# Spreading the second gate's ada row products over the down-projection steps, paced by NoSync edges to the matmuls

A Trainium2 kernel in Tile, reviewed for correctness before it was run.

## The reference

~~~python
import jax
import jax.numpy as jnp
from jax import lax
import numpy as np
D_MODEL = 2048
BATCH = 1
SEQ = 512
DEPTH = 1
D_MIX = D_MODEL
D_RWKV = D_MIX // 2
RWKV_HEAD = 64
RWKV_HEADS = D_RWKV // RWKV_HEAD
D_POOL = D_MIX - D_RWKV
POOL_WINDOWS = (2, 4, 8, 16)
N_POOL_GROUPS = len(POOL_WINDOWS)
POOL_GROUP = D_POOL // N_POOL_GROUPS
DECAY_LORA = max(32, int(round(1.8 * D_RWKV ** 0.5 / 32)) * 32)
AAA_LORA = max(32, int(round(1.8 * D_RWKV ** 0.5 / 32)) * 32)
GATE_LORA = max(32, int(round(0.6 * D_RWKV ** 0.8 / 32)) * 32)
RWKV_SPLITS = (D_RWKV, 2 * D_RWKV, 3 * D_RWKV, 3 * D_RWKV + DECAY_LORA, 3 * D_RWKV + DECAY_LORA + AAA_LORA)
N_RWKV_COLS = 3 * D_RWKV + DECAY_LORA + AAA_LORA + GATE_LORA
D_IN = N_RWKV_COLS + D_POOL
D_FF = ((8 * D_MODEL // 3 + 255) // 256) * 256
CONV_WIDTH = 3
N_MOD = 6
RMS_EPS = 1e-6
GN_EPS = 64e-5
L2_EPS = 1e-12
kernel_name = 'hymba_rwkv7_pool_convffn_adaln'
def _rmsnorm(x, g):
    xf = x.astype(jnp.float32)
    y = xf * lax.rsqrt(jnp.mean(xf * xf, axis=-1, keepdims=True) + RMS_EPS)
    return (y * g.astype(jnp.float32)).astype(x.dtype)
def _token_shift(z):
    return jnp.pad(z, ((0, 0), (1, 0), (0, 0)))[:, :-1]
def _wkv7_scan(r, w, k, v, a, b):
    B, T, H, N = r.shape
    def step(S, inp):
        r_t, w_t, k_t, v_t, a_t, b_t = inp
        sa = jnp.einsum('bhvk,bhk->bhv', S, a_t)
        S = S * w_t[:, :, None, :] + sa[..., None] * b_t[:, :, None, :] + v_t[..., None] * k_t[:, :, None, :]
        y = jnp.einsum('bhvk,bhk->bhv', S, r_t)
        return S, y
    xs = (jnp.moveaxis(r, 1, 0), jnp.moveaxis(w, 1, 0), jnp.moveaxis(k, 1, 0),
          jnp.moveaxis(v, 1, 0), jnp.moveaxis(a, 1, 0), jnp.moveaxis(b, 1, 0))
    S0 = jnp.zeros((B, H, N, N), jnp.float32)
    _, ys = lax.scan(step, S0, xs)
    return jnp.moveaxis(ys, 0, 1)
def _rwkv7_mixer(p, mu, w0, w2, a0, a2, g2, k_k, k_a, r_k, ln_w, ln_b):
    B, T, _ = p.shape
    f32 = jnp.float32
    p = p + mu * (_token_shift(p) - p)
    r, k, v, xw, xa, xg = jnp.split(p, list(RWKV_SPLITS), axis=-1)
    w = -jax.nn.softplus(-(w0 + jnp.tanh(xw) @ w2)) - 0.5
    a = jax.nn.sigmoid(a0 + xa @ a2)
    g = jax.nn.sigmoid(xg) @ g2
    def heads(z):
        return z.reshape(B, T, RWKV_HEADS, RWKV_HEAD)
    kk = heads(k * k_k).astype(f32)
    kk = kk / jnp.maximum(jnp.sqrt(jnp.sum(kk * kk, axis=-1, keepdims=True)), L2_EPS)
    k = k * (1.0 + (a - 1.0) * k_a)
    r_h, k_h, v_h, a_h = heads(r), heads(k), heads(v), heads(a)
    decay = jnp.exp(-jnp.exp(heads(w).astype(f32)))
    y = _wkv7_scan(r_h.astype(f32), decay, k_h.astype(f32), v_h.astype(f32),
                   -kk, kk * a_h.astype(f32))
    mean = jnp.mean(y, axis=-1, keepdims=True)
    var = jnp.mean(jnp.square(y - mean), axis=-1, keepdims=True)
    y = ((y - mean) * lax.rsqrt(var + GN_EPS)).reshape(B, T, D_RWKV)
    y = (y * ln_w.astype(f32) + ln_b.astype(f32)).astype(p.dtype)
    bonus = jnp.sum(r_h * k_h * r_k, axis=-1, keepdims=True) * v_h
    return (y + bonus.reshape(B, T, D_RWKV)) * g
def _pool_mixer(u, pool_w, pool_b, pool_scale):
    B, T, _ = u.shape
    uf = u.astype(jnp.float32).reshape(B, T, N_POOL_GROUPS, POOL_GROUP)
    cs = jnp.cumsum(uf, axis=1)
    pos = jnp.arange(1, T + 1, dtype=jnp.float32)
    outs = []
    for gi, win in enumerate(POOL_WINDOWS):
        c_g = cs[:, :, gi]
        lag = jnp.pad(c_g, ((0, 0), (win, 0), (0, 0)))[:, :T]
        mean = (c_g - lag) / jnp.minimum(pos, win)[None, :, None]
        outs.append(mean - uf[:, :, gi])
    z = jnp.stack(outs, axis=2).astype(u.dtype)
    z = jnp.einsum('btgc,gcd->btgd', z, pool_w) + pool_b
    return z.reshape(B, T, D_POOL) * pool_scale
def _conv_ffn(h, w_up, conv_w, conv_b, w_down):
    T = h.shape[1]
    u = h @ w_up
    up = jnp.pad(u, ((0, 0), (CONV_WIDTH - 1, 0), (0, 0)))
    y = conv_b
    for j in range(CONV_WIDTH):
        y = y + conv_w[j] * up[:, j:j + T]
    val, gate = jnp.split(y, 2, axis=-1)
    return (jax.nn.silu(gate) * val) @ w_down
def setup_inputs(seed: int = 0) -> dict:
    key = jax.random.key(seed)
    ks = jax.random.split(key, 27)
    L = DEPTH
    def nrm(k, shape, scale):
        return jax.random.normal(k, shape, jnp.float32) * scale
    ratio = jnp.arange(D_RWKV, dtype=jnp.float32) / (D_RWKV - 1)
    w0 = (-7.0 + 5.0 * ratio ** 0.85 + 0.5)[None, :] + nrm(ks[5], (L, D_RWKV), 0.1)
    return {
        'x': nrm(ks[0], (BATCH, SEQ, D_MODEL), 1.0),
        'c': nrm(ks[1], (BATCH, D_MODEL), 1.0),
        'w_ada': nrm(ks[2], (L, D_MODEL, N_MOD * D_MODEL), D_MODEL ** -0.5),
        'b_ada': nrm(ks[3], (L, N_MOD * D_MODEL), 0.01),
        'norm1_g': 1.0 + nrm(ks[4], (L, D_MODEL), 0.05),
        'w_in': nrm(ks[6], (L, D_MODEL, D_IN), D_MODEL ** -0.5),
        'mu_shift': jax.random.uniform(ks[7], (L, N_RWKV_COLS), jnp.float32),
        'w0': w0,
        'w2': nrm(ks[8], (L, DECAY_LORA, D_RWKV), 0.5 * DECAY_LORA ** -0.5),
        'a0': nrm(ks[9], (L, D_RWKV), 0.1),
        'a2': nrm(ks[10], (L, AAA_LORA, D_RWKV), AAA_LORA ** -0.5),
        'g2': nrm(ks[11], (L, GATE_LORA, D_RWKV), GATE_LORA ** -0.5),
        'k_k': 0.85 + nrm(ks[12], (L, D_RWKV), 0.05),
        'k_a': 1.0 + nrm(ks[13], (L, D_RWKV), 0.05),
        'r_k': nrm(ks[14], (L, RWKV_HEADS, RWKV_HEAD), 0.1),
        'ln_x_w': 1.0 + nrm(ks[15], (L, D_RWKV), 0.05),
        'ln_x_b': nrm(ks[16], (L, D_RWKV), 0.01),
        'pool_w': nrm(ks[17], (L, N_POOL_GROUPS, POOL_GROUP, POOL_GROUP), POOL_GROUP ** -0.5),
        'pool_b': nrm(ks[18], (L, N_POOL_GROUPS, POOL_GROUP), 0.01),
        'pool_scale': 1.0 + nrm(ks[19], (L, D_POOL), 0.05),
        'w_out': nrm(ks[20], (L, D_MIX, D_MODEL), D_MIX ** -0.5),
        'norm2_g': 1.0 + nrm(ks[21], (L, D_MODEL), 0.05),
        'w_up': nrm(ks[22], (L, D_MODEL, 2 * D_FF), D_MODEL ** -0.5),
        'conv_w': nrm(ks[23], (L, CONV_WIDTH, 2 * D_FF), CONV_WIDTH ** -0.5),
        'conv_b': nrm(ks[24], (L, 2 * D_FF), 0.01),
        'w_down': nrm(ks[25], (L, D_FF, D_MODEL), D_FF ** -0.5),
        'norm_f_g': 1.0 + nrm(ks[26], (D_MODEL,), 0.05),
    }
def reference(x, c, w_ada, b_ada, norm1_g, w_in, mu_shift, w0, w2, a0, a2, g2,
              k_k, k_a, r_k, ln_x_w, ln_x_b, pool_w, pool_b, pool_scale, w_out,
              norm2_g, w_up, conv_w, conv_b, w_down, norm_f_g):
    c_act = jax.nn.silu(c)
    for l in range(DEPTH):
        mod = c_act @ w_ada[l] + b_ada[l]
        sh1, sc1, gt1, sh2, sc2, gt2 = jnp.split(mod[:, None, :], N_MOD, axis=-1)
        h = _rmsnorm(x, norm1_g[l]) * (1.0 + sc1) + sh1
        p = h @ w_in[l]
        y_rwkv = _rwkv7_mixer(p[..., :N_RWKV_COLS], mu_shift[l], w0[l], w2[l], a0[l], a2[l],
                              g2[l], k_k[l], k_a[l], r_k[l], ln_x_w[l], ln_x_b[l])
        y_pool = _pool_mixer(p[..., N_RWKV_COLS:], pool_w[l], pool_b[l], pool_scale[l])
        mix = jnp.concatenate([y_rwkv, y_pool], axis=-1) @ w_out[l]
        x = x + gt1 * mix
        h = _rmsnorm(x, norm2_g[l]) * (1.0 + sc2) + sh2
        x = x + gt2 * _conv_ffn(h, w_up[l], conv_w[l], conv_b[l], w_down[l])
    return _rmsnorm(x, norm_f_g)
_drawn_inputs = setup_inputs
def setup_inputs(seed=0):
    import zlib
    import numpy as np
    out = dict(_drawn_inputs(seed))
    spreads = {}
    factors = {'b_ada': 3.512,
     'w2': 2.745,
     'a0': 5.366,
     'ln_x_w': 4.883,
     'ln_x_b': 46.041,
     'pool_b': 8.0,
     'pool_scale': 2.686,
     'conv_b': 8.0}
    for name, (base, spread) in spreads.items():
        noise = np.random.default_rng([zlib.crc32(name.encode()), seed]).standard_normal(out[name].shape)
        drawn = base * np.exp(spread * noise) if base else spread * noise
        out[name] = jnp.asarray(drawn.astype(out[name].dtype))
    for name, factor in factors.items():
        out[name] = (out[name] * factor).astype(out[name].dtype)
    return out
~~~

## The kernel before

This version passed the check below.

Parts that the change does not touch are left out, as marked.

~~~python
from contextlib import ExitStack
import numpy as np
import concourse.bass as bass
import concourse.tile as tile
from concourse import mybir
from concourse._compat import with_exitstack
F32 = mybir.dt.float32
F32R = mybir.dt.float32r
BF16 = mybir.dt.bfloat16
AF = mybir.ActivationFunctionType
ALU = mybir.AluOpType
PSUM = bass.MemoryType.PSUM
P = 128
T = 512
D = 2048
KT = D // P
NF = 44
NP = 8
NC = 4
C = 64
NK = T // C
NQ = 4
WC = 512
NW = 10
NB = 8
Q = float(np.exp(-0.5))
WINS = (2, 4, 8, 16)
NORD = 5
NSEV = 26
NPC = 4
DK = 4
COLS = {}
_n = 0
for _name, _w in (
    ("b_ada", 96), ("n1", 16), ("n2", 16), ("nf", 16), ("mu", 27), ("w0", 8), ("a0", 8),
    ("kk", 8), ("ka", 8), ("rk", 8), ("lnw", 8), ("lnb", 8), ("pb", 8), ("psc", 8),
    ("cw", 264), ("cb", 88),
):
    COLS[_name] = _n
    _n += _w
NCOL = _n
POOLS = (3, 1, 2, 0)
WIN_ORDER = ["T0", "T1", "T2", "r0", "k0", "v0", "r1", "k1", "v1"]
for _p in range(2, NP):
    WIN_ORDER += [f"r{_p}", f"k{_p}", f"v{_p}"]
POOL_ORDER = [f"u{2 * _g + _i}" for _g in POOLS for _i in range(2)]
MIX_ORDER = [0, 1, 2, 3] + [8 + 2 * _g + _i for _g in POOLS for _i in range(2)] + [4, 5, 6, 7]
NM = 14
@with_exitstack
def block_kernel(ctx, tc, a, out, stop=None, dbg=None):
    nc = tc.nc
    V, S, G, PE = nc.vector, nc.scalar, nc.gpsimd, nc.tensor
    cp = ctx.enter_context(tc.tile_pool(name="const", bufs=1))
    actp = ctx.enter_context(tc.tile_pool(name="act", bufs=1))
    wp = ctx.enter_context(tc.tile_pool(name="wts", bufs=2))
    vec = cp.tile([P, NCOL], F32, tag="vec", name="vec")
    nc.sync.dma_start(vec, a["vec"][:, :])
    cmat = cp.tile([P, 4, P], F32, tag="cmat", name="cmat")
    nc.sync.dma_start(cmat, a["cmat"][:, :, :])
    ident, bones, cent, ones = (cmat[:, i, :] for i in range(4))
    masks = cp.tile([P, 2, C], F32, tag="masks", name="masks")
    nc.sync.dma_start(masks, a["mask2"][:, :, :])
    mlev = cp.tile([P, 2, 64], F32, tag="mlev", name="mlev")
    nc.sync.dma_start(mlev, a["mlev"][:, :, :])
    scanm = cp.tile([P, 2 * NK, C + 1], BF16, tag="scanm", name="scanm")
    nc.gpsimd.memset(scanm, 1.0)
    nc.gpsimd.memset(scanm[:, :, 0:1], 0.0)
    prec = cp.tile([P, 16], F32, tag="prec", name="prec")
    nc.sync.dma_start(prec, a["prec"][:, :])
    def col(name, i):
        return vec[:, COLS[name] + i : COLS[name] + i + 1]
    def cols(name, lo, hi):
        return vec[:, COLS[name] + lo : COLS[name] + hi]
    eps = cp.tile([P, 3], F32, tag="eps", name="eps")
    nc.gpsimd.memset(eps[:, 0:1], 1e-6)
    nc.gpsimd.memset(eps[:, 1:2], 64e-5)
    nc.gpsimd.memset(eps[:, 2:3], 0.0)
    drv = cp.tile([P, 27 + 8 + 8], F32, tag="drv", name="drv")
    V.tensor_scalar(drv[:, 0:27], cols("mu", 0, 27), -1.0, 1.0, op0=ALU.mult, op1=ALU.add)
    V.tensor_scalar(drv[:, 27:35], cols("ka", 0, 8), -1.0, 1.0, op0=ALU.mult, op1=ALU.add)
    V.tensor_mul(drv[:, 35:43], cols("pb", 0, 8), cols("psc", 0, 8))
    mod = cp.tile([P, 96], F32, tag="mod", name="mod")
    gsc1 = cp.tile([P, KT], F32, tag="gsc1", name="gsc1")
    gsc2 = cp.tile([P, KT], F32, tag="gsc2", name="gsc2")
    b1p = cp.tile([P, KT], F32, tag="b1p", name="b1p")
    V.tensor_scalar_add(b1p, cols("b_ada", 16, 32), 1.0)
    mark = [None, None]
    def split_weights(src, eng=V):
        w = src.shape[-1]
        raw = wp.tile([P, WC], F32, tag="wraw", name="wraw", bufs=4)
        nc.sync.dma_start(raw[:, 0:w], src)
        hi = wp.tile([P, WC], F32R, tag="whi", name="whi", bufs=3)
        mark[0] = S.copy(hi[:, 0:w], raw[:, 0:w]).ins
        lo = wp.tile([P, WC], F32R, tag="wlo", name="wlo", bufs=3)
        mark[1] = eng.tensor_tensor(lo[:, 0:w], raw[:, 0:w], hi[:, 0:w].bitcast(F32), op=ALU.subtract).ins
        return hi, lo
    def mm3(ps, wh, wl, xh, xl, start, stop):
        PE.matmul(ps, wh, xh, start=start, stop=False)
        PE.matmul(ps, wh, xl, start=False, stop=False)
        return PE.matmul(ps, wl, xh, start=False, stop=stop)
    def project(ps, src, acts, start=True, stop=True, engs=(V,)):
        n = len(acts)
        for k0 in range(0, n, WC // P):
            nk = min(WC // P, n - k0)
            wh, wl = split_weights(src[:, k0 * P : (k0 + nk) * P], engs[k0 // 4 % len(engs)])
            for kk in range(nk):
                k = k0 + kk
                sl = slice(kk * P, (kk + 1) * P)
                last = mm3(ps, wh[:, sl], wl[:, sl], *acts[k], start=start and k == 0, stop=stop and k == n - 1)
        return last
    def slots(k, tag="a"):
        return (actp.tile([P, T], F32R, tag=f"{tag}h{k}", name=f"{tag}h{k}"),
                actp.tile([P, T], F32R, tag=f"{tag}l{k}", name=f"{tag}l{k}"))
    def split_act(k, src):
        hi, lo = slots(k)
        S.copy(hi, src)
        V.tensor_tensor(lo, src, hi[:, :].bitcast(F32), op=ALU.subtract)
        return hi, lo
    def modulate(hi, lo, tmp, x, rstd, scale, bias):
        V.scalar_tensor_tensor(tmp, x, scale, rstd, op0=ALU.mult, op1=ALU.mult)
        S.activation(hi, tmp, AF.Identity, bias=bias)
        V.scalar_tensor_tensor(lo, tmp, bias, hi.bitcast(F32), op0=ALU.add, op1=ALU.subtract)
    def rms_stats(ps, acts, start=True, stop=True):
        n = acts.shape[1] // P
        for i in range(n):
            PE.matmul(ps[:, i : i + 1], acts[:, i * P : (i + 1) * P], ones[:, 0:1], start=start, stop=stop)
    def rms_rows(pool, ps, n):
        r = pool.tile([P, NC], F32, tag="rstd", name="rstd", bufs=2)
        S.activation(r[:, 0:n], ps[:, 0:n], AF.Sqrt, bias=eps[:, 0:1], scale=1.0 / D)
        V.reciprocal(r[:, 0:n], r[:, 0:n])
        dg = pool.tile([P, n, P], F32, tag="rdiag", name="rdiag", bufs=1)
        for i in range(n):
            V.tensor_scalar_mul(dg[:, i, :], ident, r[:, i : i + 1])
        return dg
    def rms_bcast(psb, dg, n):
        PE.matmul(psb[:, 0 : n * P], ones, dg[:, 0:n, :], start=True, stop=True)
    cact = tc.dram_tile([1, D], F32, name="cact")
    mixd = [tc.dram_tile([P, T], F32, name=f"mixd{i}") for i in range(16)]
    first = {}
    p0ctx = ExitStack()
    p0 = p0ctx.enter_context(tc.tile_pool(name="p0", bufs=1))
    if True:
        cb = p0.tile([P, D], F32, tag="cb", name="cb")
        nc.sync.dma_start(cb, a["c"][0:1, :].partition_broadcast(P))
        S.activation(cb, cb, AF.Silu)
        nc.sync.dma_start(cact, cb[0:1, :])
        su = {}
        rstd = p0.tile([P, T], F32, tag="rs0", name="rs0")
        ps0ctx = ExitStack()
        ps0 = ps0ctx.enter_context(tc.tile_pool(name="ps0", bufs=1, space=PSUM))
        def pf_bank(i):
            return ps0.tile([P, T], F32, tag=f"pf{i}", name=f"pf{i}")
        def ada_row(j):
            wa = p0.tile([P, D], F32, tag="wa", name="wa", bufs=4)
            nc.sync.dma_start(wa, a["ada1"][j, :, :])
            jk = p0.tile([P, D], BF16, tag="jk", name="jk", bufs=1)
            V.scalar_tensor_tensor(jk, wa, 1.0, cb, op0=ALU.mult, op1=ALU.mult, accum_out=mod[:, j : j + 1])
        def feed(banks, src, k, hl):
            n = len(banks)
            for i0 in range(0, n, WC // P):
                m = min(WC // P, n - i0)
                wh, wl = split_weights(src[k, :, i0 * P : (i0 + m) * P])
                for ii in range(m):
                    sl = slice(ii * P, (ii + 1) * P)
                    mm3(banks[i0 + ii], wh[:, sl], wl[:, sl], *hl, start=k == 0, stop=k == KT - 1)
        pu = [pf_bank(i) for i in range(7)]
        xs, H1 = [], []
        acc = p0.tile([P, T], F32, tag="sacc", name="sacc")
        for k in range(KT):
            if k % 2 == 0:
                xt = p0.tile([P, 2, T], F32, tag=f"x{k // 2}", name=f"x{k // 2}")
                nc.sync.dma_start(xt, a["xT"][:, k : k + 2, :])
                xs += [xt[:, 0, :], xt[:, 1, :]]
            ada_row(16 + k)
            V.scalar_tensor_tensor(gsc1[:, k : k + 1], mod[:, 16 + k : 17 + k], b1p[:, k : k + 1],
                                   col("n1", k), op0=ALU.add, op1=ALU.mult)
            hi, lo = slots(k)
            S.activation(hi, xs[k], AF.Copy, scale=gsc1[:, k : k + 1])
            V.scalar_tensor_tensor(lo, xs[k], gsc1[:, k : k + 1], hi[:, :].bitcast(F32), op0=ALU.mult, op1=ALU.subtract)
            H1.append((hi, lo))
            feed(pu, a["winu"], k, H1[k])
            if k == 0:
                S.activation(acc, xs[k], AF.Square)
            else:
                sq = p0.tile([P, T], F32, tag="sq", name="sq", bufs=2)
# ... lines 186 to 192 left out
        S.copy(rstd, psb)
        pu.append(pf_bank(7))
        project(pu[7], a["winu7"], H1)
        for i in range(8):
            t = p0.tile([P, T], F32, tag="us", name="us", bufs=2)
# ... lines 198 to 202 left out
        H = []
        for k in range(KT):
            ada_row(k)
            V.tensor_add(mod[:, k : k + 1], mod[:, k : k + 1], col("b_ada", k))
            h = p0.tile([P, T], F32, tag="h", name="h", bufs=2)
            hi, lo = slots(k)
            modulate(hi[:, :], lo[:, :], h, xs[k], rstd, gsc1[:, k : k + 1], mod[:, k : k + 1])
            H.append((hi, lo))
            feed(pf, a["win0"], k, H[k])
        p0ctx.close()
        actx = ExitStack()
        ra = actx.enter_context(tc.tile_pool(name="ra", bufs=1, reuse_waits="tile"))
        if True:
            def shift(ps, m, dst):
                S.activation(dst, ps, AF.Copy, scale=drv[:, m : m + 1])
                V.scalar_tensor_tensor(dst[:, 1:T], ps[:, 0 : T - 1], col("mu", m), dst[:, 1:T],
                                       op0=ALU.mult, op1=ALU.add)
            WID = {"EM": 2 * (16 + T), "EP": 2 * (16 + T), "K": 2 * (16 + T)}
            def cell(tag, name):
                return ra.tile([P, WID.get(tag, 2 * T)], F32, tag=tag, name=name)
            def two(t):
                return t[:, 0 : 2 * T].rearrange("p (x t) -> p x t", x=2)
            xwa = ra.tile([P, T], F32, tag="xwa", name="xwa")
# ... lines 226 to 229 left out
            for i in range(2):
# ... lines 231 to 233 left out
                hi = ra.tile([P, T], F32R, tag=f"xgh{i}", name=f"xgh{i}")
                S.copy(hi, t)
                xgh.append(hi)
            xg1h, xg2 = xgh
            xg1l = ra.tile([P, T], F32R, tag="xg1l", name="xg1l")
            V.tensor_tensor(xg1l, xg[:, 0, :], xg1h[:, :].bitcast(F32), op=ALU.subtract)
            V.tensor_tensor(xg2[64:96, :], xg[64:96, 1, :], xg2[64:96, :].bitcast(F32), op=ALU.subtract)
            RKV = ("R", "K", "V")
# ... lines 242 to 245 left out
    def load_pw(gi):
        t = ra.tile([P, 2 * T], F32, tag="war", name="pw", bufs=2)
# ... lines 248 to 252 left out
    def pool(gi):
# ... lines 254 to 266 left out
        z = two(cell("INV", "z"))
        V.scalar_tensor_tensor(z, cur[:, :, 16:], 1.0 / win, upad[:, :, 16:], op0=ALU.mult, op1=ALU.subtract)
        V.tensor_mul(z[:, :, 0:win], cur[:, :, 16 : 16 + win], prec[:, None, 0:win].to_broadcast([P, 2, win]))
        dve = V.tensor_sub(z[:, :, 0:win], z[:, :, 0:win], upad[:, :, 16 : 16 + win])
        mx = two(cell("AL", "mxp"))
# ... lines 272 to 280 left out
    psa = psctx.enter_context(tc.tile_pool(name="psa", bufs=1, space=PSUM, reuse_waits="tile"))
    def mmtile():
        return psa.tile([P, T], F32, tag="mm", name="mm", bufs=2)
    def batch():
        return psa.tile([P, 2, T], F32, tag="bt", name="bt", bufs=2)
    def chain():
        return psa.tile([P, 2, T], F32, tag="ch", name="ch")
# ... lines 288 to 291 left out
    HS = (slice(0, 64), slice(64, 128))
    HEADS = [(x, h) for h in range(2) for x in range(2)]
    TURNS = [(x, h) for x in range(2) for h in range(2)]
# ... lines 295 to 298 left out
    sall = ra.tile([P, 2, NK, C], F32, tag="sall", name="sall")
    G.memset(sall, 0.0)
    cq = [None]
    modq = ra.tile([P, 2, 48], F32, tag="modq", name="modq")
    def ada_rest(n0, n1):
        for n in range(n0, n1):
            kq, j = divmod(n, 48)
            if j == 0:
                cq[0] = ra.tile([P, 2 * T], F32, tag="cq", name="cq")
                nc.sync.dma_start(cq[0], cact[0:1, kq * 2 * T : (kq + 1) * 2 * T].partition_broadcast(P))
            wa = ra.tile([P, 2 * T], F32, tag="war", name="war", bufs=2)
            nc.sync.dma_start(wa, a["ada2"][kq, j, :, :])
            V.scalar_tensor_tensor(wa, wa, 1.0, cq[0], op0=ALU.mult, op1=ALU.mult,
                                   accum_out=modq[:, kq, j : j + 1])
    def slab(t):
        return t[:, 0 : 2 * T].rearrange("p (x c t) -> p x c t", x=2, c=NK)
    def rows(t):
        return t[:, 0 : 2 * T].rearrange("p (s t) -> p s t", t=C)
    def lead(t):
# ... lines 318 to 324 left out
    def front(g, rkv):
        r, k, v = rkv
        lws = []
        for x in range(2):
            lw = ra.tile([P, P], F32, tag="lw", name="lw", bufs=2)
            nc.sync.dma_start(lw, a["lora"][2 * g + x, :, 0, :])
            lws.append(lw)
        def c2(name, x):
            return col(name, 2 * g + x)
# ... lines 334 to 344 left out
        for x in range(2):
            act = S.activation(two(al)[:, x, :], psal[:, x, :], AF.Sigmoid, bias=c2("a0", x))
        with tc.issue_after(act.ins):
            act = S.preload_act_table_set("natural_log_exp_and_others")
        n = 2 * NK * (C + 1)
        V.tensor_tensor_scan(sg[:, 0:n], scanm[:, :, :].rearrange("p c t -> p (c t)"), sg[:, 0:n], 0.0,
                             op0=ALU.mult, op1=ALU.add)
        cs = lead(sg)
        mid = ra.tile([P, 2 * NK, 1], F32, tag="mid", name="mid")
# ... lines 354 to 357 left out
        fdec = ra.tile([P, 2 * NK, 1], F32, tag="fdec", name="fdec", bufs=2)
        with tc.issue_after(act.ins):
            S.activation(ep[:, 0:n], sg[:, 0:n], AF.Exp, scale=-Q)
            S.activation(em[:, 0:n], sg[:, 0:n], AF.Exp, scale=Q)
# ... lines 362 to 367 left out
        V.tensor_scalar_max(flat(inv), wide(psn), 1e-24)
        with tc.issue_after(act.ins):
            S.activation(flat(inv), flat(inv), AF.Ln)
            S.activation(flat(inv), flat(inv), AF.Exp, scale=-0.5)
        for x in range(2):
            norm = V.scalar_tensor_tensor(two(inv)[:, x, :], two(k)[:, x, :], c2("kk", x), two(inv)[:, x, :],
                                          op0=ALU.mult, op1=ALU.mult)
        return (al, ep, em, inv, fdec), norm
    def rest(g, rkv, fr):
# ... lines 377 to 380 left out
        ar = ra.tile([P, 2 * NK, 2, C], F32, tag="ar", name="ar")
        arx = ar[:, :, :, :].rearrange("p (x c) w t -> p x c w t", x=2)
        V.scalar_tensor_tensor(ar[:, :, 0, :], rows(inv), -1.0, lead(ep)[:, :, 0:C], op0=ALU.mult, op1=ALU.mult)
        bt = inv
        V.tensor_mul(flat(bt), flat(inv), flat(al))
        V.tensor_mul(rows(bt), rows(bt), lead(em)[:, :, 1:])
        V.tensor_mul(ar[:, :, 1, :], rows(r), lead(ep)[:, :, 1:])
        def scores(src, t):
            out = ra.tile([P, 2, NK, 2, C], F32, tag=f"s{src}", name=f"s{src}")
            for hh in range(2):
# ... lines 391 to 395 left out
                V.tensor_tensor(out[:, :, 4 * hh : 4 * hh + 4, :, :].rearrange("p x c w t -> p x c (w t)"),
                                ps[:, :, :].rearrange("p x (c u) -> p x c u", c=4),
                                masks[:, :, :].rearrange("p w t -> p (w t)")[:, None, None, :].to_broadcast(
                                    [P, 2, 4, 2 * C]), op=ALU.mult)
            return out
        def by_token(tag, src, mat):
# ... lines 402 to 416 left out
        nl = ra.tile([P, 16, 16], F32, tag="nl", name="nl")
        nc.sync.dma_start(nl, dn[:, :, :, :, :].rearrange("s i j a t -> (s i j) a t"))
        X = cell("X", "X")
# ... lines 420 to 426 left out
        ktv = kt[:, 0 : 2 * NK * (C + 1)].rearrange("p (s t) -> p s t", t=C + 1)
        V.tensor_mul(ktv[:, :, 1:], rows(k2), lead(em)[:, :, 1:])
        for x in range(2):
            V.scalar_tensor_tensor(two(k2)[:, x, :], two(r)[:, x, :], c2("rk", x), two(k2)[:, x, :],
                                   op0=ALU.mult, op1=ALU.mult)
        tb = by_token("TB", bt, ident)
        ktx = ktv.rearrange("p (x c) t -> p x c t", x=2)[:, :, :, 1:]
# ... lines 434 to 441 left out
        sk = ra.tile([P, 2, NK, 2, C], F32, tag="sk", name="sk")
# ... lines 443 to 457 left out
        xyl = ra.tile([P, 2, 16, 16], F32, tag="xyl", name="xyl")
        V.tensor_copy(xyl[:, 1, :, :], nl)
        V.memset(xyl[:, 1, :, :].rearrange("p a t -> p (a t)")[:, 0:256:17], 1.0)
        prod = ra.tile([P, 64], F32, tag="prod", name="prod")
# ... lines 462 to 482 left out
        Y = cell("Y", "Y")
# ... lines 484 to 506 left out
        Y = slab(Y)
# ... lines 508 to 518 left out
        for c in range(NK):
            if c:
                for x, h in TURNS:
                    PE.matmul(pc[ty(h), x, 0:C], arx[HS[h], x, c, 0, :], sall[HS[h], x, c, :], start=True, stop=True)
                R = ra.tile([P, 2, C], F32, tag="rc", name="rc", bufs=2)
                V.tensor_add(R, pc[:, :, 0:C], xv[:, :, c, :])
            else:
                R = xv[:, :, 0, :]
# ... lines 527 to 532 left out
            if c:
                sf = ra.tile([P, 2, C], F32, tag="sf", name="sf")
# ... lines 535 to 578 left out
        for x in range(2):
            lw = ra.tile([P, 2, P], F32, tag="lg", name="lg", bufs=2)
            nc.sync.dma_start(lw, a["lora"][2 * g + x, :, 1:3, :])
            gw = ra.tile([P, 3, P], F32R, tag="gw", name="gw")
# ... lines 583 to 596 left out
    def win_some(pairs, which):
        for p, i in [(p, i) for p in pairs for i in which]:
            ps = win_tile(3 + 3 * p + i)
            t = ra.tile([P, T], F32, tag="spill", name="spill", bufs=2)
# ... lines 601 to 615 left out
    UNDER = {0: POOLS[0:1], 1: POOLS[1:2], 2: POOLS[2:4]}
# ... lines 617 to 619 left out
    for g in range(NQ):
        pairs = (2 * g + 2, 2 * g + 3)
        with hp():
            quad = rest(g, rkv, fr)
            next(quad)
        if g < NQ - 1:
            win_some(pairs, (1,))
# ... lines 627 to 633 left out
        with hp():
            next(quad)
        if g < NQ - 1:
            with tc.high_priority(offset=50000):
                fr, norm = front(g + 1, (r, k, None))
        with hp():
            next(quad, None)
            if g < NQ - 1:
                rkv = [r, k] + load_cells(g + 1, (2,))
        if g < NQ - 1:
            ada_rest(24 * g, 24 * g + 24)
        if g == 2:
            V.tensor_add(mod[:, 32:48], modq[:, 0, 0:16], modq[:, 1, 0:16])
            V.tensor_add(mod[:, 32:48], mod[:, 32:48], cols("b_ada", 32, 48))
    M = []
    def load_mix(i):
        t = wp.tile([P, WC], F32, tag="wraw", name="mxl", bufs=4)
        nc.sync.dma_start(t, mixd[MIX_ORDER[i]])
        M.append(split_act(i, t))
    for i in range(NM):
        load_mix(i)
    part = []
    for f in range(NW):
# ... lines 657 to 660 left out
        project(ps, a["wout"][f, :, 0 : NM * P], M)
        V.scalar_tensor_tensor(xt[:, f % 2, :], ps, mod[:, 32 + f : 33 + f], xt[:, f % 2, :], op0=ALU.mult, op1=ALU.add)
        d = tc.dram_tile([P, T], F32, name=f"part{f}")
        nc.sync.dma_start(d, xt[:, f % 2, :])
        part.append(d)
    ada_rest(72, 96)
    V.tensor_add(mod[:, 48:80], modq[:, 0, 16:48], modq[:, 1, 16:48])
    V.tensor_add(mod[:, 48:80], mod[:, 48:80], cols("b_ada", 48, 80))
    V.scalar_tensor_tensor(gsc2, mod[:, 64:80], 1.0, cols("n2", 0, 16), op0=ALU.add, op1=ALU.mult)
    M += last_mix
    psctx.close()
# ... lines 672 to 674 left out
    rb = ctx.enter_context(tc.tile_pool(name="rb", bufs=1, reuse_waits="tile"))
    psm = ctx.enter_context(tc.tile_pool(name="psm", bufs=8, space=PSUM, reuse_waits="tile"))
    HT = T // 2
    H2 = [(rb.tile([P, T], F32R, tag=f"hh{k}", name=f"hh{k}"), rb.tile([P, T], F32R, tag=f"hl{k}", name=f"hl{k}"))
# ... lines 679 to 681 left out
    def stage(name):
        st = ExitStack()
        return st, st.enter_context(tc.tile_pool(name=name, bufs=1, reuse_waits="tile"))
    def bank():
        return psm.tile([P, T], F32, tag="b", name="b")
    def half(acts, hf):
        sl = slice(hf * HT, (hf + 1) * HT)
        return [(h[:, sl], l[:, sl]) for h, l in acts]
    def sumsq(acc, src, lo, hi, fresh):
        if fresh:
            S.activation(acc[:, lo:hi], src, AF.Square)
        else:
            t = rx.tile([P, T], F32, tag="h2", name="sqx", bufs=2)
            S.activation(t[:, lo:hi], src, AF.Square)
            V.tensor_add(acc[:, lo:hi], acc[:, lo:hi], t[:, lo:hi])
    def residual(f, ps, gate, acc, lo, hi, fresh):
        V.scalar_tensor_tensor(x2[f][:, lo:hi], ps, gate, x2[f][:, lo:hi], op0=ALU.mult, op1=ALU.add)
        sumsq(acc, x2[f][:, lo:hi], lo, hi, fresh)
    def norm_rows(acc):
# ... lines 701 to 707 left out
    def second_norm(hf, rstd, k):
        hs = slice(hf * HT, (hf + 1) * HT)
        t = rx.tile([P, T], F32, tag="h2", name="h2", bufs=2)[:, 0:HT]
        hi, lo = H2[k]
        modulate(hi[:, hs], lo[:, hs], t, x2[k][:, hs], rstd, gsc2[:, k : k + 1], mod[:, 48 + k : 49 + k])
    def up_first(hf, k):
        hs = slice(hf * HT, (hf + 1) * HT)
        wh, wl = split_weights(a["wup0"][k, :, :], G if hf == 0 and k % 2 else V)
        for i in range(4):
            sl = slice(i * P, (i + 1) * P)
            mm3(ups[i][:, hs], wh[:, sl], wl[:, sl], H2[k][0][:, hs], H2[k][1][:, hs], start=k == 0, stop=k == KT - 1)
    def conv(c, j, tag):
        y = rb.tile([P, T], F32, tag=tag, name=tag, bufs=2)
        S.activation(y, c, AF.Identity, bias=col("cb", j), scale=col("cw", 176 + j))
        V.scalar_tensor_tensor(y[:, 1:T], c[:, 0 : T - 1], col("cw", 88 + j), y[:, 1:T], op0=ALU.mult, op1=ALU.add)
        V.scalar_tensor_tensor(y[:, 2:T], c[:, 0 : T - 2], col("cw", j), y[:, 2:T], op0=ALU.mult, op1=ALU.add)
        return y
    def gate_pair(j, yv, yg):
# ... lines 726 to 728 left out
    def gated(j, cv, cg):
        gate_pair(j, conv(cv, j, "t0"), conv(cg, NF + j, "t1"))
    rxctx, rx = stage("rx")
    acc = rx.tile([P, T], F32, tag="acc", name="acc")
    x2 = []
    for f in range(KT):
        t = rx.tile([P, T], F32, tag=f"x2_{f}", name=f"x2_{f}")
        nc.sync.dma_start(t, part[f] if f < NW else a["xT"][:, f, :])
        x2.append(t)
    for f in range(NW):
        ps = bank()
        project(ps, a["wout"][f, :, NM * P :], M[NM:])
        residual(f, ps, mod[:, 32 + f : 33 + f], acc, 0, T, f == 0)
    def out_half(hf, f, engs=(V,)):
        ps = bank()[:, 0:HT]
        project(ps, a["wout"][f, :, :], half(M, hf), engs=engs)
        residual(f, ps, mod[:, 32 + f : 33 + f], acc, hf * HT, (hf + 1) * HT, False)
    for f in range(NW, KT):
        out_half(0, f)
# ... lines 748 to 778 left out
    def slot(i):
        return actp.tile([P, T], F32R, tag=f"a{'hl'[i // 16]}{i % 16}", name="tk")
    HK = KT // 2
    TK = []
    def token_sums(i):
        bb = up.tile([P, 2, T], F32, tag="raw", name="bb", bufs=2)
# ... lines 785 to 787 left out
        tt = up.tile([P, 2, T], F32, tag=("sh", "sl")[i % 2], name="tt", bufs=2)
        t1, t2, t3, t4 = (tt[:, q // 2, (q % 2) * HT : (q % 2 + 1) * HT] for q in range(4))
        G.tensor_tensor(t1, bb[:, 0, HT:], bb[:, 0, 0:HT], op=ALU.subtract)
        G.tensor_tensor(t3, bb[:, 1, HT:], bb[:, 0, HT:], op=ALU.subtract)
        G.tensor_tensor(t2, bb[:, 1, HT:], t1, op=ALU.subtract)
        G.tensor_tensor(t4, t2, bb[:, 1, 0:HT], op=ALU.subtract)
        return tt
    def token_split(i, tt):
        got = []
        for q in range(2):
            hi, lo = slot(2 * i + q), slot(16 + 2 * i + q)
            S.copy(hi, tt[:, q, :])
            V.tensor_tensor(lo, tt[:, q, :], hi[:, :].bitcast(F32), op=ALU.subtract)
            got += half([(hi, lo)], 0) + half([(hi, lo)], 1)
        TK.append(got)
    tts = [token_sums(i) for i in range(4)]
    at = 0
    for j in range(2, NORD):
        tiles = []
        for i in range(2):
            ps = bank()
            last = project(ps, a["wup"][2 * j + i - 4, :, :], H2)
            tiles.append(ps)
            for _ in range((1, 1, 2, 1, 2, 1)[2 * j + i - 4]):
                with tc.issue_after(mark[0]), tc.issue_after(mark[1]):
                    token_split(at, tts[at])
                at += 1
                if at + 3 < HK:
                    tts.append(token_sums(at + 3))
        gated(j, *tiles)
    W2 = 2 * P
    def load_four(n):
        raw = up.tile([P, 4, W2], F32, tag="raw", name="raw", bufs=2)
        nc.sync.dma_start(raw, a["wups"][n // NPC, n % NPC, :, :, :])
        return raw
    def weight_sums(raw):
        sa = wp.tile([P, WC], F32, tag="wraw", name="sums", bufs=4)[:, :].rearrange("p (n w) -> p n w", n=2)
        sb2 = wp.tile([P, WC], F32, tag="wlo", name="sums", bufs=3)[:, :].rearrange("p (n w) -> p n w", n=2)
# ... lines 826 to 829 left out
    def parts(tag, srcs):
        m = sum(t.shape[1] for t in srcs)
        hi = up.tile([P, m, W2], F32R, tag=tag + "h", name=tag + "h", bufs=2)
        lo = up.tile([P, m, W2], F32R, tag=tag + "l", name=tag + "l", bufs=2)
        n = 0
        for t in srcs:
            sl = slice(n, n + t.shape[1])
            act = S.copy(hi[:, sl, :], t)
            dve = V.tensor_tensor(lo[:, sl, :], t, hi[:, sl, :].bitcast(F32), op=ALU.subtract)
            n += t.shape[1]
        return [(hi[:, i, :], lo[:, i, :]) for i in range(m)], (act, dve)
    def product(q, c, w, xs_):
        for i in range(2):
            sl = slice(i * P, (i + 1) * P)
            mm3(q, w[0][:, sl], w[1][:, sl], *xs_[i], start=c == 0 and i == 0, stop=c == NPC - 1 and i == 1)
    def combine(q):
        cv = up.tile([P, T], F32, tag="cv", name="cv")
        cg = up.tile([P, T], F32, tag="cg", name="cg")
        u = up.tile([P, 3, HT], F32, tag="u", name="u")
        A1, B1 = slice(0, HT), slice(HT, T)
        S.copy(cg[:, A1], q[1])
        V.tensor_tensor(cv[:, A1], cg[:, A1], q[2], op=ALU.add)
# ... lines 852 to 855 left out
        V.tensor_tensor(cv[:, B1], u[:, 2, :], q[3], op=ALU.add)
        V.scalar_tensor_tensor(cg[:, A1], u[:, 1, :], -1.0, q[4], op0=ALU.mult, op1=ALU.subtract)
        return cv, cg
    def plain_tiles():
        for j in range(NORD + NSEV, NF):
            yv = None
            for i in range(2):
                ps = bank()
                for k0 in range(0, KT, WC // P):
                    k1 = k0 + WC // P
                    project(ps, a["wup"][2 * (j - NSEV) + i - 4, :, k0 * P : k1 * P], H2[k0:k1],
                            start=k0 == 0, stop=k1 == KT)
                    if k1 == KT:
                        y = conv(ps, j + NF * i, f"t{i}")
                        if i:
                            gate_pair(j, yv, y)
                        yv = y
                    yield
    NST = NSEV * NPC
    others = plain_tiles()
# ... lines 876 to 879 left out
    for n in range(NST):
        c = n % NPC
        if n + 1 < NST:
# ... lines 883 to 885 left out
            if n + 2 < NST:
                raws.append(load_four(n + 2))
        with tc.issue_after(marks[0].ins), tc.issue_after(marks[1].ins):
            sw, _ = parts("s", sums)
        (a22, a11, a12), (s1, s3, s2, s4) = pw, sw
        ks = (2 * c, 2 * c + 1)
        b11, b21, b22 = half([H2[k] for k in ks], 0), half([H2[k + HK] for k in ks], 0), half([H2[k + HK] for k in ks], 1)
        t1, t2, t3, t4 = ([TK[k][i] for k in ks] for i in range(4))
        if c == 0:
            q = {}
# ... lines 896 to 899 left out
        if n >= 2:
            next(others, None)
        for m, w, xs_ in ((6, s2, t2), (7, s3, t3), (5, s1, t1), (3, s4, b22)):
            if c == 0:
                q[m] = bank()[:, 0:HT]
            product(q[m], c, w, xs_)
        if c == NPC - 1:
            gated(NORD + n // NPC, *combine(q))
        if n + 1 < NST:
            sums, pw = nsums, npw
    for _ in others:
        pass
    upctx.close()
    rxctx, rx = stage("rd")
    x2 = []
    for f in range(KT):
        t = rx.tile([P, T], F32, tag=f"x2_{f}", name=f"x2_{f}")
        nc.sync.dma_start(t, x2d[f])
        x2.append(t)
    acc = rx.tile([P, T], F32, tag="acc", name="acc")
    def gate(f):
        return mod[:, 80 + f : 81 + f]
    def act_tiles(k0):
        got = []
        for k in range(k0, k0 + DK):
            t = wp.tile([P, WC], F32, tag="wraw", name="ald", bufs=4)
            nc.sync.dma_start(t, actd[k])
            got.append(split_act(k % KT, t))
        return got
    def down(ps, f, k0, n, acts, start, stop):
        project(ps, a["wdn"][f, :, k0 * P : (k0 + n) * P], acts, start=start, stop=stop)
    def finish(hf, k, rstd):
        hs = slice(hf * HT, (hf + 1) * HT)
        V.scalar_tensor_tensor(x2[k][:, hs], x2[k][:, hs], col("nf", k), rstd, op0=ALU.mult, op1=ALU.mult)
        nc.sync.dma_start(out[:, k, hs], x2[k][:, hs])
    modg = cp.tile([P, 4, KT], F32, tag="modg", name="modg")
    def ada_gate2(kq, js):
        cb = rb.tile([P, T], F32, tag="t0", name="cb2", bufs=2)
        nc.sync.dma_start(cb, cact[0:1, kq * T : (kq + 1) * T].partition_broadcast(P))
        for j in js:
            wa = rb.tile([P, T], F32, tag="t1", name="wa3", bufs=2)
            nc.sync.dma_start(wa, a["ada3"][kq, j, :, :])
            V.scalar_tensor_tensor(wa, wa, 1.0, cb, op0=ALU.mult, op1=ALU.mult, accum_out=modg[:, kq, j : j + 1])
    pss = [bank() for _ in range(NB)]
    for k0 in range(0, NF, DK):
        A = act_tiles(k0)
        n = k0 // DK
        if 1 <= n <= 8:
            ada_gate2((n - 1) // 2, range(8 * ((n - 1) % 2), 8 * ((n - 1) % 2) + 8))
        if n == 9:
            V.tensor_add(modg[:, 0, :], modg[:, 0, :], modg[:, 1, :])
            V.tensor_add(modg[:, 2, :], modg[:, 2, :], modg[:, 3, :])
            V.tensor_add(modg[:, 0, :], modg[:, 0, :], modg[:, 2, :])
            V.tensor_add(mod[:, 80:96], modg[:, 0, :], cols("b_ada", 80, 96))
        for f in range(NB):
            down(pss[f], f, k0, DK, A, k0 == 0, k0 + DK == NF)
            if k0 + DK == NF:
                residual(f, pss[f], gate(f), acc, 0, T, f == 0)
    pss = [bank() for _ in range(NB)]
    KL = NF - 2 * DK
    for k0 in range(0, KL, DK):
        A = act_tiles(k0)
        for f in range(NB):
            down(pss[f], NB + f, k0, DK, A, k0 == 0, k0 + DK == KL)
            if k0 + DK == KL:
                V.scalar_tensor_tensor(x2[NB + f], pss[f], gate(NB + f), x2[NB + f], op0=ALU.mult, op1=ALU.add)
    A = act_tiles(KL) + act_tiles(KL + DK)
    for hf in range(2):
        for n in range(NB):
            f = NB + n
            if hf and n == 1:
                dg = norm_rows(acc[:, 0:HT])
            if hf and n == 2:
                rstd = norm_bcast(dg)
            if hf:
                for k in range(max(3 * (n - 2), 0), min(3 * (n - 1), KT) if n < 7 else KT):
                    finish(0, k, rstd)
            ps = bank()[:, 0:HT]
            down(ps, f, KL, 2 * DK, half(A, hf), True, True)
            residual(f, ps, gate(f), acc, hf * HT, (hf + 1) * HT, False)
    rstd = norm_bcast(norm_rows(acc[:, HT:T]))
    for k in range(KT):
        finish(1, k, rstd)
    rxctx.close()
def pack(x, c, w_ada, b_ada, norm1_g, w_in, mu_shift, w0, w2, a0, a2, g2, k_k, k_a, r_k, ln_x_w, ln_x_b,
         pool_w, pool_b, pool_scale, w_out, norm2_g, w_up, conv_w, conv_b, w_down, norm_f_g):
    f = np.float32
    A = lambda t: np.asarray(t, f)
    C = np.ascontiguousarray
    o = {}
    def tall(v):
        return A(v).reshape(-1, P).T
    vec = np.zeros((P, NCOL), f)
    def put(name, v):
        v = tall(v)
        vec[:, COLS[name] : COLS[name] + v.shape[1]] = v
    put("b_ada", b_ada[0]); put("n1", norm1_g[0]); put("n2", norm2_g[0]); put("nf", norm_f_g)
    mu = np.zeros(27 * P, f)
    mu[: 3360] = A(mu_shift[0])
    mu[3360:3424] = np.tile(mu[3328:3360], 2)
    put("mu", mu)
    put("w0", w0[0]); put("a0", a0[0]); put("kk", k_k[0]); put("ka", k_a[0]); put("rk", A(r_k[0]).reshape(-1))
    put("lnw", ln_x_w[0]); put("lnb", ln_x_b[0]); put("pb", A(pool_b[0]).reshape(-1)); put("psc", pool_scale[0])
    put("cw", A(conv_w[0]).reshape(-1)); put("cb", conv_b[0])
    o["vec"] = vec
    o["c"] = A(c)
    o["xT"] = C(A(x)[0].T.reshape(KT, P, T).transpose(1, 0, 2))
    wa = A(w_ada[0]).T.reshape(96, P, D)
    o["ada1"] = C(wa[:32])
    o["ada2"] = C(wa[32:80].reshape(48, P, 2, 2 * T).transpose(2, 0, 1, 3))
    o["ada3"] = C(wa[80:].reshape(16, P, 4, T).transpose(2, 0, 1, 3))
    wi = A(w_in[0])
    starts = {"T0": 3072, "T1": 3200, "T2": 3328}
# ... lines 1013 to 1047 left out
    eye = np.eye(P, dtype=f)
    bo = (i[:, None] // 64 == i[None] // 64).astype(f)
    o["cmat"] = C(np.stack([eye, bo, eye - bo / f(64), np.ones((P, P), f)], 1))
    ti = (i % 64)[:, None]
    ss = np.arange(64)[None]
    o["mask2"] = C(np.stack([(ti < ss).astype(f), (ti <= ss).astype(f)], 1))
    ml = np.zeros((P, 2, 64), f)
    for n, kb in enumerate((4, 5)):
        tt = (i % 64)[:, None]
        ml[:, n] = ((tt >> kb) % 2 == 1) & ((ss >> kb) == (tt >> kb) - 1)
    o["mlev"] = ml
    o["prec"] = C(np.broadcast_to(1.0 / np.arange(1, 17, dtype=f), (P, 16)))
    return o
def kernel(**inputs):
# ... lines 1062 to 1065 left out
    args = {
        n: nc.dram_tensor(n, v.shape, mybir.dt.from_np(v.dtype), kind="ExternalInput").ap()
        for n, v in arrays.items()
    }
    out = nc.dram_tensor("out", (P, KT, T), F32, kind="ExternalOutput").ap()
# ... lines 1071 to 1076 left out
~~~

## The change

The rows that form the last modulation gate were computed in bursts of eight at the start of the down-projection blocks, which crowded VectorE while it was also splitting weights. The new version turns `ada_gate2` into a generator that keeps one row loaded ahead. `gate_step` consumes one row every second projection and ties it to the latest `project` matmul with a NoSync edge. The work is also divided by use: the first pass builds gate columns 0 to 7 and the second pass builds columns 8 to 15, each finished by a small sum plus `b_ada`.

~~~diff
--- before.py
+++ after.py
@@ -84,8 +84,12 @@
     gsc2 = cp.tile([P, KT], F32, tag="gsc2", name="gsc2")
     b1p = cp.tile([P, KT], F32, tag="b1p", name="b1p")
     V.tensor_scalar_add(b1p, cols("b_ada", 16, 32), 1.0)
     mark = [None, None]
+    beats = []
+    def in_step(op, beat):
+        tc.add_manual_dep(op.ins, beat.name, mybir.DependencyInfo(mybir.DependencyClass.NoSync,
+                                                                  mybir.DependencyReason.DATA), reason="pace")
     def split_weights(src, eng=V):
         w = src.shape[-1]
         raw = wp.tile([P, WC], F32, tag="wraw", name="wraw", bufs=4)
         nc.sync.dma_start(raw[:, 0:w], src)
@@ -106,8 +110,9 @@
             for kk in range(nk):
                 k = k0 + kk
                 sl = slice(kk * P, (kk + 1) * P)
                 last = mm3(ps, wh[:, sl], wl[:, sl], *acts[k], start=start and k == 0, stop=stop and k == n - 1)
+            beats.append(last.ins)
         return last
     def slots(k, tag="a"):
         return (actp.tile([P, T], F32R, tag=f"{tag}h{k}", name=f"{tag}h{k}"),
                 actp.tile([P, T], F32R, tag=f"{tag}l{k}", name=f"{tag}l{k}"))
@@ -932,36 +937,50 @@
         hs = slice(hf * HT, (hf + 1) * HT)
         V.scalar_tensor_tensor(x2[k][:, hs], x2[k][:, hs], col("nf", k), rstd, op0=ALU.mult, op1=ALU.mult)
         nc.sync.dma_start(out[:, k, hs], x2[k][:, hs])
     modg = cp.tile([P, 4, KT], F32, tag="modg", name="modg")
-    def ada_gate2(kq, js):
-        cb = rb.tile([P, T], F32, tag="t0", name="cb2", bufs=2)
-        nc.sync.dma_start(cb, cact[0:1, kq * T : (kq + 1) * T].partition_broadcast(P))
-        for j in js:
-            wa = rb.tile([P, T], F32, tag="t1", name="wa3", bufs=2)
-            nc.sync.dma_start(wa, a["ada3"][kq, j, :, :])
-            V.scalar_tensor_tensor(wa, wa, 1.0, cb, op0=ALU.mult, op1=ALU.mult, accum_out=modg[:, kq, j : j + 1])
+    def ada_gate2(js):
+        loaded = []
+        for kq in range(4):
+            cb = rb.tile([P, T], F32, tag="t0", name="cb2", bufs=2)
+            nc.sync.dma_start(cb, cact[0:1, kq * T : (kq + 1) * T].partition_broadcast(P))
+            for j in js:
+                wa = rb.tile([P, T], F32, tag="t1", name="wa3", bufs=2)
+                nc.sync.dma_start(wa, a["ada3"][kq, j, :, :])
+                loaded.append((wa, cb, modg[:, kq, j : j + 1]))
+                if len(loaded) == 2:
+                    yield loaded.pop(0)
+        yield loaded.pop(0)
+    def gate_step(rows, n, js):
+        if n % 2 or n < 6:
+            return
+        row = next(rows, None)
+        if row:
+            wa, cb, got = row
+            in_step(V.scalar_tensor_tensor(wa, wa, 1.0, cb, op0=ALU.mult, op1=ALU.mult, accum_out=got), beats[-1])
+        if n == 4 + 2 * 4 * len(js):
+            r = slice(js[0], js[-1] + 1)
+            V.tensor_add(modg[:, 0, r], modg[:, 0, r], modg[:, 1, r])
+            V.tensor_add(modg[:, 2, r], modg[:, 2, r], modg[:, 3, r])
+            V.tensor_add(modg[:, 0, r], modg[:, 0, r], modg[:, 2, r])
+            V.tensor_add(mod[:, 80 + js[0] : 81 + js[-1]], modg[:, 0, r], cols("b_ada", 80 + js[0], 81 + js[-1]))
+    rows = ada_gate2(range(NB))
     pss = [bank() for _ in range(NB)]
     for k0 in range(0, NF, DK):
         A = act_tiles(k0)
-        n = k0 // DK
-        if 1 <= n <= 8:
-            ada_gate2((n - 1) // 2, range(8 * ((n - 1) % 2), 8 * ((n - 1) % 2) + 8))
-        if n == 9:
-            V.tensor_add(modg[:, 0, :], modg[:, 0, :], modg[:, 1, :])
-            V.tensor_add(modg[:, 2, :], modg[:, 2, :], modg[:, 3, :])
-            V.tensor_add(modg[:, 0, :], modg[:, 0, :], modg[:, 2, :])
-            V.tensor_add(mod[:, 80:96], modg[:, 0, :], cols("b_ada", 80, 96))
         for f in range(NB):
             down(pss[f], f, k0, DK, A, k0 == 0, k0 + DK == NF)
+            gate_step(rows, k0 // DK * NB + f, range(NB))
             if k0 + DK == NF:
                 residual(f, pss[f], gate(f), acc, 0, T, f == 0)
     pss = [bank() for _ in range(NB)]
     KL = NF - 2 * DK
+    rows = ada_gate2(range(NB, KT))
     for k0 in range(0, KL, DK):
         A = act_tiles(k0)
         for f in range(NB):
             down(pss[f], NB + f, k0, DK, A, k0 == 0, k0 + DK == KL)
+            gate_step(rows, k0 // DK * NB + f, range(NB, KT))
             if k0 + DK == KL:
                 V.scalar_tensor_tensor(x2[NB + f], pss[f], gate(NB + f), x2[NB + f], op0=ALU.mult, op1=ALU.add)
     A = act_tiles(KL) + act_tiles(KL + DK)
     for hf in range(2):
~~~

## The check

The check is the build for the chip, then a run in the instruction-level simulator with its race detector on. The run must end, and the outputs must be finite and agree with the reference within bounds. The ways it can end:

A. it passes
B. a data race: two accesses to the same memory (SBUF, PSUM or DRAM) that nothing orders, a PSUM bank conflict among them
C. a semaphore race: a wait that different increments can meet, or an increment or clear that is not ordered with a wait and can change what the wait sees
D. deadlock or hang: instructions wait on each other for ever, whether the build finds the cycle, the simulator stops, or the run times out
E. NaN or inf turns up in an output or on the way
F. wrong values: finite, but they differ from the reference by more than the check allows
G. a read of memory that was never written or still holds another tile's data, or an access out of bounds
H. the build refuses the kernel: no space, an operand or instruction that the hardware rules do not allow, or a check of the builder such as low-precision accumulation
I. the chip stops the program with an error

## The review, before the run

**Row counts.** `ada_gate2(js)` loads 4 × 8 = 32 rows. It yields 31 inside the loops and one after them. `gate_step` acts at even n from 6, so row i is consumed at n = 6 + 2i and row 31 at n = 68. The closing test `n == 4 + 2 * 4 * len(js)` is also 68, so the four adds follow all 32 products in program order. Safe in itself.

**First pass.** There are 11 blocks of 8, so n runs from 0 to 87. `residual(f, pss[f], gate(f), ...)` runs only in the last block, n = 80 to 87. `mod[:, 80:88]` is written at n = 68. Safe.

**Second pass: the least trusted place.** `KL = NF - 2 * DK` is 36, so there are 9 blocks and n runs from 0 to 71. The last block is k0 = 32, with n = 64 + f.
- In that block each f runs `down`, then `gate_step`, then `V.scalar_tensor_tensor(x2[NB + f], pss[f], gate(NB + f), ...)`.
- `mod[:, 88:96]` is written only at n = 68, which is f = 4.
- At f = 0, 1, 2, 3 (n = 64 to 67) the code reads `gate(8)` to `gate(11)`, that is `mod[:, 88:92]`, before that write exists in program order.
- At f = 4 the adds come before the read, so f = 4 to 7 are good.

**Does anything else fill those columns?** The visible writers of `mod` cover 0:16, 16:32, 32:48 and 48:80. The old code wrote all of 80:96 at block 9 of the first pass, before either use. The new first pass writes only 80:88. `mod` lies in the `const` pool with `bufs=1` and its own tag, so no earlier tile should have left data there.

Tile follows program order for conflicting accesses. It makes the write at n = 68 wait for the four early reads and cannot move the reads behind it. There is no race, only a read of unwritten columns.

**Consequence.** The simulator holds NaN in never-written SBUF. The scalar operand is NaN, so `x2[8]` to `x2[11]` become NaN. In the final loop `residual` squares them into `acc`. The norm's sum over features then makes `rstd` NaN for every token, so the whole output is lost.

**Slots.** Tag `t1` has two slots and at most two `wa` tiles are live. The third load follows the product that frees the first. Tag `t0` has two slots. At a `kq` boundary the old and the new `cb` are both live, which fits. `conv` used these tags earlier and is finished. No slot cycle is seen.

**Pacing edge.** `in_step` points a VectorE product at `beats[-1]`, the matmul of the `down` just issued. That matmul does not depend on the product, so there is no cycle. NoSync adds no semaphore. The real orders (DMA to `wa`, `wa` to `modg`, `modg` to `mod`) remain Tile's. `beats` is never empty at this point, because `project` has already run many times.

**PSUM.** The eight `bank()` tiles and the start and stop flags are unchanged. `start=k0 == 0` still opens each group, and the groups sit in separate banks.

**Shapes.** `r = slice(js[0], js[-1] + 1)` has width 8, and `80 + js[0] : 81 + js[-1]` has width 8 on both `mod` and `b_ada`. `accum_out` is one column. All in bounds.

**Numerics.** The summation order over `kq` is the old one.

**E or G.** The cause is a read of unwritten columns inside a tile that is otherwise written. A build check on whole tiles would not see it. The NaN fill should expose it as a non-finite value, unless the tool reports the read itself.

Chances: A 3%, B 2%, C 1%, D 3%, E 52%, F 3%, G 33%, H 2%, I 1%.

Forecast: E.

## The result

The version read memory that it had not written, or went out of bounds.

~~~text
RuntimeError: Attempt to read data for sbuf tensor mod_85 (id: 14) accessed memory that's uninitialized
~~~

## The repair

A later version passed the same check. Against the failing version:

~~~diff
--- before.py
+++ after.py
@@ -1,10 +1,11 @@
 from contextlib import ExitStack
+import itertools
 import numpy as np
 import concourse.bass as bass
 import concourse.tile as tile
 from concourse import mybir
 from concourse._compat import with_exitstack
 F32 = mybir.dt.float32
 F32R = mybir.dt.float32r
 BF16 = mybir.dt.bfloat16
 AF = mybir.ActivationFunctionType
@@ -944,48 +945,49 @@
             cb = rb.tile([P, T], F32, tag="t0", name="cb2", bufs=2)
             nc.sync.dma_start(cb, cact[0:1, kq * T : (kq + 1) * T].partition_broadcast(P))
             for j in js:
                 wa = rb.tile([P, T], F32, tag="t1", name="wa3", bufs=2)
                 nc.sync.dma_start(wa, a["ada3"][kq, j, :, :])
                 loaded.append((wa, cb, modg[:, kq, j : j + 1]))
                 if len(loaded) == 2:
                     yield loaded.pop(0)
         yield loaded.pop(0)
-    def gate_step(rows, n, js):
+    rows = itertools.chain(ada_gate2(range(NB)), ada_gate2(range(NB, KT)))
+    def gate_step(n):
         if n % 2 or n < 6:
             return
         row = next(rows, None)
         if row:
             wa, cb, got = row
             in_step(V.scalar_tensor_tensor(wa, wa, 1.0, cb, op0=ALU.mult, op1=ALU.mult, accum_out=got), beats[-1])
-        if n == 4 + 2 * 4 * len(js):
-            r = slice(js[0], js[-1] + 1)
+        done = (n - 4) // 2
+        if done in (4 * NB, 4 * KT):
+            lo = done // 4 - NB
+            r = slice(lo, lo + NB)
             V.tensor_add(modg[:, 0, r], modg[:, 0, r], modg[:, 1, r])
             V.tensor_add(modg[:, 2, r], modg[:, 2, r], modg[:, 3, r])
             V.tensor_add(modg[:, 0, r], modg[:, 0, r], modg[:, 2, r])
-            V.tensor_add(mod[:, 80 + js[0] : 81 + js[-1]], modg[:, 0, r], cols("b_ada", 80 + js[0], 81 + js[-1]))
-    rows = ada_gate2(range(NB))
+            V.tensor_add(mod[:, 80 + lo : 80 + lo + NB], modg[:, 0, r], cols("b_ada", 80 + lo, 80 + lo + NB))
     pss = [bank() for _ in range(NB)]
     for k0 in range(0, NF, DK):
         A = act_tiles(k0)
         for f in range(NB):
             down(pss[f], f, k0, DK, A, k0 == 0, k0 + DK == NF)
-            gate_step(rows, k0 // DK * NB + f, range(NB))
+            gate_step(k0 // DK * NB + f)
             if k0 + DK == NF:
                 residual(f, pss[f], gate(f), acc, 0, T, f == 0)
     pss = [bank() for _ in range(NB)]
     KL = NF - 2 * DK
-    rows = ada_gate2(range(NB, KT))
     for k0 in range(0, KL, DK):
         A = act_tiles(k0)
         for f in range(NB):
             down(pss[f], NB + f, k0, DK, A, k0 == 0, k0 + DK == KL)
-            gate_step(rows, k0 // DK * NB + f, range(NB, KT))
+            gate_step((NF + k0) // DK * NB + f)
             if k0 + DK == KL:
                 V.scalar_tensor_tensor(x2[NB + f], pss[f], gate(NB + f), x2[NB + f], op0=ALU.mult, op1=ALU.add)
     A = act_tiles(KL) + act_tiles(KL + DK)
     for hf in range(2):
         for n in range(NB):
             f = NB + n
             if hf and n == 1:
                 dg = norm_rows(acc[:, 0:HT])
             if hf and n == 2:
~~~

## Which parts matter

Each of these was run through the same check:

- only the part of the repair at lines 2 to 2 (from `import numpy as np`) of the failing version: read memory that it had not written, or went out of bounds, as before
- only the part of the repair at lines 960 to 961 (from `if n == 4 + 2 * 4 * len(js):`) of the failing version: read memory that it had not written, or went out of bounds, as before

## Why

**The fault.** The second pass reads four gate columns before the code that writes them.

`KL = NF - 2 * DK` is 44 - 8 = 36, so the second loop has nine blocks. The step number `k0 // DK * NB + f` restarts at 0 and ends at 71. `gate_step` does nothing for odd n or for n below 6, so row i is consumed at n = 6 + 2i. The 32 rows of `ada_gate2(range(NB, KT))` therefore end at n = 68. The closing test `if n == 4 + 2 * 4 * len(js):` is also 4 + 64 = 68. Only there is `mod[:, 88:96]` written.

The consumer runs in the last block, k0 = 32, where n = 64 + f. For each f the order is `down`, `gate_step`, then the `V.scalar_tensor_tensor` with `gate(NB + f)`. At f = 0 to 3 that reads columns 88 to 91 of `mod`, and the write comes at f = 4. Columns 92 to 95 are read after it. Program order fixes this: the late write must wait for the earlier reads, so no scheduling could help.

The first pass has 11 blocks. The same n = 68 falls in block 8 there, before the reads at n = 80 to 87. The version before wrote all of `mod[:, 80:96]` in block 9 of the first pass. The simulator refused the read in `mod_85`. Its message names neither the column nor the trip, but these four reads are the only ones in the changed code that precede their write.

**The repair.** Three things work together.
- `itertools.chain(...)` makes one stream of 64 rows.
- The second loop calls `gate_step((NF + k0) // DK * NB + f)`, so n runs on from 88 to 159.
- The test `done in (4 * NB, 4 * KT)` fires at n = 68 and n = 132.

After n = 68 the first pass now also takes rows 32 to 40, at n = 70 to 86. The second pass loses no steps to a new n < 6 wait. Row 63 is taken at n = 132, which is f = 4 of the second pass's sixth block (k0 = 20). The reads begin at n = 152. Every column is written before it is read, so this cures the fault rather than silencing the check.

**Parts.** The import alone changes nothing and failed as before; it only serves the chain. The new test alone also failed. With n restarting, `done` reaches 32 at n = 68 in each pass, and 64 would need n = 132, which a count ending at 71 never reaches. The write stays too late. The use of `lo` in place of `js` in the last `V.tensor_add` follows from the dropped argument.

The chain and the continued count were not run without the new test. A smaller cure may be to drop `n < 6` and close at the 32nd row: rows at n = 0 to 62 would finish just before n = 64 (not run).

## On a chip

Yes: the four reads precede the write in program order, so a chip would scale `pss[0]` to `pss[3]` by whatever those columns held and add the result to `x2[8]` to `x2[11]`, and `acc` would carry any error into the norm of every feature. This rests on the code; nothing shown says what unwritten SBUF holds on a chip.

## The review in hindsight

The review named the cause exactly but chose another letter. The deciding step was the count: n = 64 to 67 read `gate(8)` to `gate(11)`, while the write waits for n = 68.

The letter went wrong at "The NaN fill should expose it as a non-finite value, unless the tool reports the read itself." That assumed the bad operand would first be noticed as a value. The read of unwritten bytes comes before any arithmetic on them, and the simulator refused it there, before any NaN result was reported. The review had itself called it "only a read of unwritten columns", which is what G describes. The check records how the run ends, and the read is the earlier event.

The other checks (slots of `t0` and `t1`, the NoSync edge, shapes, the first pass) hold up and agree with the repaired version, which keeps the slots, the edge, the slice widths and the write at n = 68, and passes.

## What to carry to other kernels

When work is spread over loop steps, compute the step of the last product and the step of the first consumer for each loop separately. A pacing that fits an 11-block loop was too slow for a 9-block one. A counter that restarts also pays any start delay again. A tile written in parts needs this check column range by column range, because earlier writes to other columns do not cover the new read.
